# A change to a kernel

A Trainium2 kernel in raw Bass. Each change is traced through the code before it is run; then its result is given, and at the end why.

## The inputs

From the reference program:

~~~python
D_MODEL = 1024
BATCH = 1
SEQ = 256
DEPTH = 2
FOX_HEADS = 8
FOX_HEAD_DIM = 64
FOX_WIDTH = FOX_HEADS * FOX_HEAD_DIM
MLA_HEADS = 8
MLA_NOPE_DIM = 64
MLA_ROPE_DIM = 32
MLA_V_DIM = 64
MLA_WIDTH = MLA_HEADS * MLA_V_DIM
D_MIX = FOX_WIDTH + MLA_WIDTH
Q_LORA_RANK = 256
KV_LORA_RANK = 128
ROPE_THETA = 10000.0
IN_WIDTH = 3 * FOX_WIDTH + FOX_HEADS + Q_LORA_RANK + KV_LORA_RANK + MLA_ROPE_DIM
Q_BLOCK = 128
N_GROUPS = 8
EXPERTS_PER_GROUP = 4
N_EXPERTS = N_GROUPS * EXPERTS_PER_GROUP
TOP_K_IN_GROUP = 2
D_EXPERT = 256
EXPERT_BLOCK = 128
NORM_EPS = 1e-6
MIX_WIDTH = D_MODEL // 2
RET_HEAD_DIM = 128
RET_HEADS = MIX_WIDTH // RET_HEAD_DIM
RET_CHUNK = 128
ROPE_BASE = 10000.0
RWKV_HEAD_DIM = 64
RWKV_HEADS = MIX_WIDTH // RWKV_HEAD_DIM
DECAY_LORA = 64
AAA_LORA = 64
GATE_LORA = 128
CONV_WIDTH = 3
N_BRANCHES = 3
RET_COLS = 4 * MIX_WIDTH
RWKV_COLS = 3 * MIX_WIDTH + DECAY_LORA + AAA_LORA + GATE_LORA
CONV_COLS = 3 * MIX_WIDTH
N_GROUPS_2 = 4
TOP_K = 2
def setup_inputs(seed=0):
    out = dict(first_inputs(seed))
    for name, value in second_inputs(seed + 1).items():
        if name != "x":
            out[name + "_2"] = value
    return out
def setup_inputs(seed=0):
    import zlib
    import numpy as np
    out = dict(_drawn_inputs(seed))
    spreads = {}
    factors = {'q_norm': 2.889,
     'norm1_g_2': 3.206,
     'norm2_g_2': 3.994,
     'final_norm_g_2': 8.601,
     'b_ada_2': 2.672,
     'b_gate_2': 8.0,
     'ret_gn_g_2': 8.0,
     'rwkv_k_k_2': 17.804,
     'rwkv_gn_g_2': 29.979,
     'b_router_group_2': 22.755,
     'b_router_expert_2': 7.081}
    for name, (base, spread) in spreads.items():
        noise = np.random.default_rng([zlib.crc32(name.encode()), seed]).standard_normal(out[name].shape)
        drawn = base * np.exp(spread * noise) if base else spread * noise
        out[name] = __import__('jax').numpy.asarray(drawn.astype(out[name].dtype))
    for name, factor in factors.items():
        out[name] = (out[name] * factor).astype(out[name].dtype)
    return out
~~~

## The kernel

This version passes the check below. Parts that the changes do not touch are left out, as marked.

~~~python
from contextlib import ExitStack
import numpy as np
import concourse.bass as bass
from concourse import mybir
F32 = mybir.dt.float32
I32 = mybir.dt.int32
ALU = mybir.AluOpType
ACT = mybir.ActivationFunctionType
AX = mybir.AxisListType.X
P = 128
L = 2
T = 256
TT = T // P
D = 1024
KT = D // P
HEADS = 8
HD = 64
NOPE, ROPE = 64, 32
QKD = NOPE + ROPE
# ... lines 20 to 24 left out
MW = 512
MT = MW // P
RH = 4
CH = 32
NCH = P // CH
EPS, HEPS, REPS = 1e-6, 1e-5, 64e-5
BIG = 1e30
RING = 6
SLOT = 4096
UQ_N, UKV_N = HEADS * QKD, HEADS * 2 * HD
CONST = {}
def constants():
# ... lines 37 to 56 left out
    scale = np.float32(P ** -0.5)
# ... lines 58 to 67 left out
    put("inner", np.tile((np.arange(T) % CH != 0)[None, :], (P, 1)))
# ... lines 69 to 89 left out
def build(nc, dram, out):
    ctx = ExitStack()
    with ctx:
# ... lines 93 to 95 left out
        def sem(name):
            s = owners[-1].enter_context(nc.semaphore(name))
            layer_sems.append(s)
            return s
# ... lines 100 to 116 left out
        arena = sb("arena", [P, 17920])
# ... lines 118 to 122 left out
        pc = sb("pc", [P, MT, TT * NCH])
        bank = [ctx.enter_context(nc.psum_tensor(f"bank{i}", [P, 512], F32)) for i in range(8)]
        def K(name, n=P):
            a, b = CONST[name]
            return cst[0:n, a:b]
# ... lines 128 to 130 left out
        def V2(name):
            a, b = VEC2[name]
            return vec[:, a:b]
# ... lines 134 to 136 left out
        def ar(at, *shape, n=P):
            size = int(np.prod(shape))
            v = arena[0:n, at:at + size]
            if len(shape) == 2:
                v = v.rearrange("p (a b) -> p a b", a=shape[0])
            if len(shape) == 3:
                v = v.rearrange("p (a b c) -> p a b c", a=shape[0], b=shape[1])
            return v
        sets = [dict(loaded=[sem(f"w_loaded{i}_{s}") for s in range(RING)], used=sem(f"w_used{i}"), vec_in=sem(f"vec_in{i}")) for i in range(2)]
# ... lines 146 to 172 left out
        def setup():
            in_loaded = sem("in_loaded")
            s_dve = sem("setup_dve")
            angles = sem("angles_ready")
# ... lines 177 to 184 left out
            with nc.Block() as block:
# ... lines 186 to 196 left out
                def _(dve):
# ... lines 198 to 206 left out
                    flat, flat2 = ang.rearrange("p a b c -> p (a b c)"), ang2.rearrange("p a b c -> p (a b c)")
# ... lines 208 to 222 left out
                    nc.vector.tensor_scalar(flat2, flat2, -1.0, float(np.pi / 2), ALU.mult, ALU.add).then_inc(angles, 1)
# ... lines 224 to 229 left out
        def norm(tag, gain, shift, at, fetch=None, ada=None, dest=None, first_of_layer=False):
            dest = xnT if dest is None else dest
            sq = ar(at, KT, T)
            rstd = ar(at + KT * T, T)
            sums = bank[3]
            sq_ready, sum_ready, ms_ready, root_ready, rstd_ready, scaled = (
                sem(f"{tag}_{n}") for n in ("sq", "sum", "ms", "root", "rstd", "scaled"))
            sems = ada_sems("ada") if ada else None
            with nc.Block() as block:
# ... lines 239 to 243 left out
                def _(act):
                    for q in range(4):
                        nc.scalar.activation(sq[:, 2 * q:2 * q + 2, :], hT[:, 2 * q:2 * q + 2, :], ACT.Square).then_inc(sq_ready, 1)
                    act.wait_ge(ms_ready, 1)
                    nc.scalar.activation(rstd, rstd, ACT.Sqrt).then_inc(root_ready, 1)
# ... lines 249 to 255 left out
                def _(pe):
                    for k in range(KT):
                        pe.wait_ge(sq_ready, k // 2 + 1)
# ... lines 259 to 263 left out
                def _(dve):
# ... lines 265 to 267 left out
                    nc.vector.tensor_scalar(rstd, sums[:, 0:T], 1.0 / D, EPS, ALU.mult, ALU.add).then_inc(ms_ready, 1)
                    dve.wait_ge(root_ready, 1)
                    nc.vector.reciprocal(rstd, rstd).then_inc(rstd_ready, 1)
# ... lines 271 to 275 left out
                    dve.wait_ge(rstd_ready, 1)
# ... lines 277 to 289 left out
        mixT = ar(13648, KT, T)
# ... lines 291 to 340 left out
        def latents():
            sq_ready, ms_ready, root_ready, lat_ready, turned, lat_T, q_ready, kv_ready, kv_ready2, q_in_sbuf, forget_e, forget_l = (
                sem(f"lat_{n}") for n in ("sq", "ms", "root", "lat", "turned", "T", "q", "kv", "kv2", "qsb", "fe", "fl"))
            s_dve = sem("lat_dve")
            junk = ar(9552, QR)
            ss = ar(15712, 4)
# ... lines 347 to 352 left out
            with nc.Block() as block:
                @block.scalar
                def _(act):
                    for i in range(4):
                        t, lo, n = i % 2, (HEADS, HEADS + QR)[i // 2], (QR, KVR)[i // 2]
                        nc.scalar.activation(junk[:, 0:n], rest[:, t, lo:lo + n], ACT.Square, accum_out=ss[:, i:i + 1]).then_inc(sq_ready, 1)
                        act.wait_ge(sq_ready, i + 1)
                    act.wait_ge(ms_ready, 1)
                    nc.scalar.activation(ss, ss, ACT.Sqrt).then_inc(root_ready, 1)
                    act.wait_ge(forget_e, 1)
                    nc.scalar.activation(e, e, ACT.Exp, scale=-1.0).then_inc(forget_l, 1)
                    act.wait_ge(forget_l, 1)
                    nc.scalar.activation(e, e, ACT.Ln, bias=1.0).then_inc(forget_l, 1)
# ... lines 366 to 376 left out
                def _(dve):
                    then = step(dve, s_dve)
                    dve.wait_ge(sq_ready, 4)
                    nc.vector.tensor_scalar(ss[:, 0:2], ss[:, 0:2], 1.0 / QR, EPS, ALU.mult, ALU.add)
                    nc.vector.tensor_scalar(ss[:, 2:4], ss[:, 2:4], 1.0 / KVR, EPS, ALU.mult, ALU.add).then_inc(ms_ready, 1)
                    dve.wait_ge(root_ready, 1)
# ... lines 383 to 419 left out
        def turn_qk():
            turned = sem("qk_turned")
# ... lines 422 to 440 left out
        def attention():
            NH = 2 * HEADS
            COLS = P + T
            z_free, decay_ready, scores_ready, z_ready, top_ready, e_ready, r_ready, p_ready, p_turned, pT_ready, out_ready, out_taken = (
                sem(f"att_{n}") for n in ("zfree", "decay", "scores", "z", "top", "e", "r", "p", "turned", "pT", "out", "taken"))
            s_dve = sem("att_dve")
# ... lines 447 to 453 left out
            scale = (HD ** -0.5, QKD ** -0.5)
# ... lines 455 to 458 left out
            def v_of(h, t):
                return (fv if h < HEADS else vS)[:, t, HD * (h % HEADS):HD * (h % HEADS) + HD]
            with nc.Block() as block:
                @block.tensor
                def _(pe):
                    def scores(h):
# ... lines 465 to 470 left out
                        for t, (a, b) in enumerate(parts):
                            last = nc.tensor.matmul(o[:, a:b], q_of(h)[:, P * t:P * t + P], k_of(h)[:, 0:b - a], start=True, stop=not fox)
                            if fox:
                                last = nc.tensor.matmul(o[:, a:b], K("ones"), Z[h % 2][:, 0, 0:b - a], start=False, stop=t == 0)
                                if t == 1:
                                    last = nc.tensor.matmul(o[:, a + P:b], K("ones"), Z[h % 2][:, 1, P:T], start=False, stop=True)
                        last.then_inc(scores_ready, 1)
                    def turn(h):
# ... lines 479 to 481 left out
                        for i in range(3):
                            last = nc.tensor.transpose(bank[2 + h % 2][:, P * i:P * i + P], zb[h % 2][:, P * i:P * i + P], K("ident"))
                        last.then_inc(p_turned, 1)
                    def product(h):
# ... lines 486 to 488 left out
                        o = bank[4 + h // 2 % 2][HD * (h % 2):HD * (h % 2) + HD, :]
# ... lines 490 to 499 left out
                def _(dve):
                    then = step(dve, s_dve)
                    def decays(h):
                        if h >= 2:
                            dve.wait_ge(scores_ready, h - 1)
                        for s in range(TT):
                            last = nc.vector.tensor_scalar(Z[h % 2][:, s, :], K("tri")[:, T * s:T * s + T], lf[:, s, h:h + 1], -1.0 / scale[0],
                                                           ALU.mult, ALU.mult)
                        last.then_inc(decay_ready, 1)
                    def softmax(h):
# ... lines 510 to 513 left out
                        nc.vector.scalar_tensor_tensor(z, bank[h % 2][:, 0:COLS], scale[h // HEADS], K("causal"), ALU.mult, ALU.add).then_inc(z_ready, 1)
# ... lines 515 to 518 left out
                    def finish(h):
                        dve.wait_ge(e_ready, 2 * h + 2)
                        nc.vector.reciprocal(rec[h % 2], tot[h % 2]).then_inc(r_ready, 1)
# ... lines 522 to 524 left out
                    def take(j):
                        dve.wait_ge(out_ready, 2 * j + 2)
                        nc.vector.tensor_copy(mixT[:, j, :], bank[4 + j % 2][:, 0:T]).then_inc(out_taken, 1)
# ... lines 528 to 537 left out
                def _(act):
                    def exps(h):
                        act.wait_ge(top_ready, h + 1)
                        for t, (a, b) in enumerate(parts):
                            nc.scalar.activation(zb[h % 2][:, a:b], zb[h % 2][:, a:b], ACT.Exp, bias=top[h % 2][:, t:t + 1],
                                                 accum_out=tot[h % 2][:, t:t + 1]).then_inc(e_ready, 1)
                    def to_sbuf(h):
                        act.wait_ge(p_turned, h + 1)
                        if h >= 2:
                            act.wait_ge(out_ready, h - 1)
                        nc.scalar.copy(pT[h % 2], bank[2 + h % 2][:, 0:COLS]).then_inc(pT_ready, 1)
                    for i in range(NH + 1):
                        if i < NH:
                            exps(i)
# ... lines 552 to 559 stand in the diff
                @block.sync
                def _(sp):
                    for n in range(MOE1 + 4, MOE1 + 6):
# ... lines 563 to 596 stand in the diff
                                                       ALU.mult).then_inc(mix_ready, 1)
                    for n in range(4, 6):
                        dve.wait_ge(w_used(), n + 1)
                        for i in range(2):
                            j = 4 * (n - 4) + 2 * i
                            nc.vector.tensor_tensor(hT[:, j:j + 2, :], hT[:, j:j + 2, :], bank[4 + 2 * (n - 4) + i][:, :], ALU.add)
        qt, kt_, vt = (ar(1024 * i, TT, MW) for i in range(3))
        sgT = ar(3072, MT, T)
        mixed = ar(4096, 14, T)
        rT, kT, vT = (ar(4096 + 1024 * i, MT, T) for i in range(3))
        lowT = ar(7168, 2, T)
        convT = [ar(7680 + 1024 * i, MT, T) for i in range(3)]
        y_ret, y_rwkv, y_conv = (ar(10752 + 1024 * i, MT, T) for i in range(3))
# ... lines 610 to 631 left out
        c_wide = y_rwkv.rearrange("p j t -> p (j t)")[:, 0:KT * BAND].rearrange("p (k b) -> p k b", k=KT)
        c_rows = y_ret.rearrange("p (i j) t -> p i (j t)", i=2)
        def ada_sems(tag):
            return [sem(f"{tag}_{n}") for n in ("zero", "c", "taken", "turned", "mod")]
        def ada_products(pe, sems, first, count, b=0):
            cleared, c_ready, row_taken, row_turned, mod_ready = sems
            def turn(i):
                pe.wait_ge(row_taken, i + 1)
                for j in range(4):
                    last = nc.tensor.matmul(bank[b][:, 4 * i + j:4 * i + j + 1], c_rows[:, i % 2, P * j:P * j + P], K("ones")[:, 0:1], start=True, stop=True)
# ... lines 642 to 662 left out
        def ada_columns(dve, sems, at, count, i, g, b=0):
# ... lines 664 to 666 left out
            nc.vector.tensor_tensor(mod[:, cols], bank[b][:, 0:4 * count], V2("b_ada_2")[:, cols], ALU.add).then_inc(mod_ready, 1)
            dve.wait_ge(mod_ready, 1)
            nc.vector.scalar_tensor_tensor(gains[:, i, :], mod[:, 24 * i + 8:24 * i + 16], 1.0, V2(g), ALU.add, ALU.mult).then_inc(mod_ready, 1)
            dve.wait_ge(mod_ready, 2)
        def project2(l):
            s_dve = sem("p2_dve")
            before = ar(13824, 14, T)
            mu, cw = V2("rwkv_mu_2"), V2("conv_w_2")
            taken = [sem("p2_act_taken"), sem("p2_dve_taken")]
# ... lines 676 to 678 left out
            for n, d in enumerate((rT, kT, vT)):
# ... lines 680 to 685 left out
            with nc.Block() as block:
# ... lines 687 to 719 left out
                def _(dve):
# ... lines 721 to 724 left out
                    def convolve():
# ... lines 726 to 731 left out
                        for d in (1, 2):
                            for j in range(MT):
                                col = (2 - d) * MT + j
# ... lines 735 to 737 left out
                    def shift(a, b, n):
                        taken_up_to(n)
                        nc.vector.tensor_tensor(before[:, a:b, 1:T], mixed[:, a:b, 0:T - 1], mixed[:, a:b, 1:T], ALU.subtract)
# ... lines 741 to 751 left out
        def retention(l):
# ... lines 753 to 755 left out
            rot_ready, turned, qk_ready, s_ready, st_ready, o_ready, o_taken = (sem(f"ret_{n}") for n in ("rot", "turned", "qk", "s", "st", "o", "taken"))
            s_dve = sem("ret_dve")
# ... lines 758 to 765 left out
            with nc.Block() as block:
# ... lines 767 to 775 left out
                def _(dve):
                    then = step(dve, s_dve)
                    nc.vector.memset(c_wide, 0.0).then_inc(sems[0], 1)
                    cos, sin = (ret_tab[:, i].unsqueeze(2).broadcast_to([P, TT, RH, 64]) for i in range(2))
# ... lines 780 to 782 left out
                    nc.vector.tensor_tensor(qd, heads(qt[:, 1, :]), K("ret_q").unsqueeze(2).broadcast_to([P, RH, P]), ALU.mult).then_inc(rot_ready, 1)
                    nc.vector.tensor_tensor(kd, heads(kt_[:, 0, :]), K("ret_k").unsqueeze(2).broadcast_to([P, RH, P]), ALU.mult).then_inc(rot_ready, 1)
# ... lines 785 to 788 left out
                    dve.wait_ge(s_ready, 1)
                    nc.vector.tensor_copy(state, bank[7][:, :]).then_inc(st_ready, 1)
                    for t in range(TT):
                        dve.wait_ge(s_ready, t + 2)
                        nc.vector.tensor_tensor(st[t], bank[5 + t][:, :], K("ret_in"), ALU.mult).then_inc(st_ready, 1)
# ... lines 794 to 797 left out
                def _(pe):
# ... lines 799 to 801 left out
                    for i, x in enumerate(srcs):
                        for h in range(RH):
                            last = nc.tensor.transpose(bank[i][:, P * h:P * h + P], x[:, P * h:P * h + P], K("ident"))
# ... lines 805 to 807 left out
                    last.then_inc(s_ready, 1)
                    pe.wait_ge(qk_ready, 5)
                    pe.wait_ge(mod_ready, 1)
                    for t in range(TT):
                        for h in range(RH):
                            last = nc.tensor.matmul(bank[5 + t][:, P * h:P * h + P], tr[2 + t][:, h, :], tr[t][:, h, :], start=True, stop=True)
                        last.then_inc(s_ready, 1)
                    pe.wait_ge(st_ready, 3)
                    for h in range(RH):
                        for t in range(TT):
                            o = bank[h // 2][:, T * (h % 2) + P * t:T * (h % 2) + P * t + P]
                            last = nc.tensor.matmul(o, vt[:, t, P * h:P * h + P], st[t][:, h, :], start=True, stop=t == 0)
                            if t:
                                last = nc.tensor.matmul(o, state[:, h, :], tr[4][:, h, :], start=False, stop=True)
# ... lines 822 to 828 stand in the diff
                def _(pe):
                    for i in range(2):
                        nc.tensor.matmul(bank[i][:, :], K(sums), y[:, 2 * i:2 * i + 2, :], start=True, stop=True).then_inc(mean_ready, 1)
                    for i in range(2):
                        pe.wait_ge(sq_ready, i + 1)
# ... lines 834 to 845 stand in the diff
                    for i in range(2):
# ... lines 847 to 859 stand in the diff
        wT, aT, gT = (ar(7680 + 1024 * i, MT, T) for i in range(3))
        khT, ktT, cumT, icumT, exT = ar(0, MT, T), ar(1024, MT, T), ar(2048, MT, T), ar(3072, MT, T), ar(13824, MT, T)
        qrT = ar(14848, MT * TT * 2, P).rearrange("p (j t i) s -> p j t i s", j=MT, t=TT)
        bT, kdT = aT, ktT
        bonus = cumT
        Vtok, Ktok, Btok = ar(0, TT, MW), ar(3072, TT, MW), ar(7680, TT, MW)
# ... lines 866 to 899 stand in the diff
                    for i in range(3):
                        lo, hi, w, x = ((0, 64, lora_wa, lowT[:, 0, :]), (64, P, lora_wa, lowT[:, 0, :]), (0, P, lora_g, lowT[:, 1, :]))[i]
                        for j in range(MT):
                            last = nc.tensor.matmul(bank[2 * i + j // 2][:, T * (j % 2):T * (j % 2) + T], w[lo:hi, P * j:P * j + P], x[lo:hi, :], start=True, stop=True)
                        last.then_inc(lora_ready, 1)
                    pe.wait_ge(sq_ready, 1)
                    for i in range(2):
# ... lines 907 to 954 stand in the diff
                    (lambda j, t: kdT[:, j, P * t:P * t + P], Ktok), (lambda j, t: bT[:, j, P * t:P * t + P], Btok)]
            with nc.Block() as block:
                @block.tensor
                def _(pe):
                    for b in range(8):
                        for j in range(MT):
                            last = nc.tensor.transpose(bank[b][:, P * j:P * j + P], srcs[b // 2][0](j, b % 2), K("ident"))
                        last.then_inc(turned, 1)
                def take(eng, copy, t):
                    for i in range(4):
                        b = 2 * i + t
# ... lines 966 to 976 left out
        def rwkv_solve():
            mats, masked, akv_ready, x_ready, sq_done, pow_ready, x_prod, fin_ready, fin_taken, y_set = (
                sem(f"sol_{n}") for n in ("mats", "masked", "akv", "x", "sqr", "pow", "xprod", "fin", "taken", "yset"))
            s_dve = sem("sol_dve")
# ... lines 981 to 985 left out
            def part(x, h):
                return x[HD * (h % 2):HD * (h % 2) + HD]
            with nc.Block() as block:
                @block.tensor
                def _(pe):
                    for g, (t, h0) in enumerate(groups):
# ... lines 992 to 994 left out
                        for x, b0 in ((kdT, 0), (bT, 2)):
                            for i in range(4):
                                h = h0 + i
                                last = nc.tensor.matmul(bank[b0 + i % 2][:, T * (i // 2):T * (i // 2) + T], part(x, h)[:, h // 2, P * t:P * t + P],
                                                        part(qrT, h)[:, h // 2, t, :, :], start=True, stop=True)
                            last.then_inc(mats, 1)
                        for i in range(4):
                            h = h0 + i
                            last = nc.tensor.matmul(bank[(4, 7)[i % 2]][:, P * (i // 2):P * (i // 2) + P], part(qrT, h)[:, h // 2, t, 0, :], part(bT, h)[:, h // 2, P * t:P * t + P],
# ... lines 1004 to 1006 left out
                        for i in range(4):
                            h = h0 + i
                            nc.tensor.matmul(bank[5][:, HD * i:HD * i + HD], M2[:, i, 0:P], Vtok[:, t, HD * h:HD * h + HD], start=True, stop=True)
                            last = nc.tensor.matmul(bank[6][HD * (i % 2):HD * (i % 2) + HD, P * (i // 2):P * (i // 2) + P], Vtok[:, t, HD * h:HD * h + HD],
# ... lines 1011 to 1013 left out
                        for r in range(5):
                            if r == 0:
                                low = lambda i: Lm[:, i, :]
                                top = lambda i: M1[:, i, 0:P]
                            else:
                                pw = powers[(r - 1) % 2]
                                pe.wait_ge(pow_ready, 7 * g + (2 * r if r < 4 else 7))
                                low = lambda i, pw=pw: pw[:, 0, P * i:P * i + P]
                                top = lambda i, pw=pw: pw[:, 1, P * i:P * i + P]
                            if r < 4:
                                b0 = 2 * (r % 2)
                                for which in ((0, 1) if r < 3 else (1,)):
                                    for i in range(4):
                                        a, b = (top(i), low(i)) if which == 0 else (low(i), top(i))
# ... lines 1028 to 1035 left out
                        for i in range(4):
                            u = 4 * t + (h0 + i) // 2
                            rows, cols = slice(HD * (i % 2), HD * (i % 2) + HD), slice(P * (i // 2), P * (i // 2) + P)
# ... lines 1039 to 1049 left out
                def _(dve):
                    for g, (t, h0) in enumerate(groups):
# ... lines 1052 to 1060 left out
                        for i in range(2):
                            nc.vector.tensor_tensor(Lm[:, i:4:2, :], bank[(4, 7)[i]][:, 0:T].rearrange("p (a s) -> p a s", a=2),
                                                    K("after").unsqueeze(1).broadcast_to([P, 2, P]), ALU.mult).then_inc(masked, 1)
# ... lines 1064 to 1081 left out
        def rwkv_chain():
            gh_ready, gh_taken, next_ready, state_ready, y_ready, y_taken = (
                sem(f"chn_{n}") for n in ("gh", "taken", "next", "state", "y", "ytaken"))
            s_dve = sem("chn_dve")
            half_at = ((13824, 16896), (8704, 1024))
            G, H = ([ar(half_at[f][i], 2 * NCH, P).rearrange("p (q c) s -> p q c s", q=2) for f in range(2)] for i in range(2))
            S = [qrT[:, :, i, 0, :] for i in range(2)]
            y_bank, s_bank = bank[6], bank[7]
            with nc.Block() as block:
# ... lines 1091 to 1126 left out
                def _(dve):
# ... lines 1128 to 1130 left out
                    for t in range(TT):
                        if t:
                            dve.wait_ge(state_ready, NCH * t + 1)
                        for f in range(2):
# ... lines 1135 to 1141 left out
                            flat = G[f].rearrange("p q c s -> p (q c) s")
                            nc.vector.tensor_tensor(flat, flat, K("ident").unsqueeze(1).broadcast_to([P, 2 * NCH, P]), ALU.add).then_inc(gh_taken, 1)
                        dve.wait_ge(gh_taken, 2 * t + 2)
                        for c in range(NCH):
# ... lines 1146 to 1152 left out
                            nc.vector.tensor_tensor(ys, ys, y_bank[:, 0:4 * CH].rearrange("p (q s) -> p q s", q=4), ALU.add).then_inc(y_taken, 1)
        merged = ar(14848, KT, T)
        def merge(l):
            pair_ready, gate_ready, taken, s_dve = sem("mrg_pair"), sem("mrg_gate"), sem("mrg_taken"), sem("mrg_dve")
# ... lines 1157 to 1159 left out
            with nc.Block() as block:
# ... lines 1161 to 1186 left out
                def _(act):
                    for i in range(3):
                        for d in range(KT):
# ... lines 1190 to 1196 left out
                            nc.scalar.activation(sg[:, m % 4, :], bank[m % 8][:, 0:T], ACT.Sigmoid, bias=V2("b_gate_2")[:, m:m + 1]).then_inc(gate_ready, 1)
# ... lines 1198 to 1239 left out
        NQ = NE // QUAD
# ... lines 1241 to 1252 left out
        def moe(tag, feed, n0, f, wr, ng, bias_row, gate_col, after):
# ... lines 1254 to 1259 left out
            logits_ready, gs_ready, ge_ready, zs_ready, ze_ready, tok_turned, tok_taken, sel_ready, rank_ready, tables_ready = (
                sem(f"{tag}_{n}") for n in ("logits", "gs", "ge", "zs", "ze", "turned", "ttaken", "sel", "rank", "tables"))
            s_dve = sem(f"{tag}_dve")
            onehot_ready, low_gathered, high_gathered, low_taken, high_taken, silu_ready, hid_made, hid_turned, hidT_ready, gw_ready, gw_turned, gwT_ready, y1_done, y1_taken, y0_taken, sum_ready = (
                sem(f"{tag}_{n}") for n in ("onehot", "xlow", "xhigh", "xlowtaken", "xhightaken", "silu", "hid", "hidturned", "hidT", "gw", "gwturned", "gwT", "y1", "y1taken", "y0taken", "sum"))
# ... lines 1265 to 1272 left out
            most, rounds, cum = (ar(at + 600 + 8 * i, NQ) for i in range(3))
# ... lines 1274 to 1288 left out
            with nc.Block() as block:
# ... lines 1290 to 1320 left out
                def _(pe):
# ... lines 1322 to 1327 left out
                    for i, b in enumerate((6, 7, 4, 5)):
                        if i == 2:
                            pe.wait_ge(s_dve, 2)
# ... lines 1331 to 1353 left out
                    def combine(ready=None):
                        for d in range(KT):
                            last = nc.tensor.matmul(bank[d // 2][:, T * (d % 2):T * (d % 2) + T], Yw[:, P * d:P * d + P], gwT, start=False, stop=ready is not None, skip_group_check=True)
                            if ready is not None and d % 2:
                                last.then_inc(ready, 1)
# ... lines 1359 to 1417 left out
                def _(act):
# ... lines 1419 to 1426 left out
                    nc.scalar.activation(ge, gs, ACT.Exp).then_inc(ge_ready, 1)
# ... lines 1428 to 1430 left out
                    nc.scalar.activation(ez, zs, ACT.Exp).then_inc(ze_ready, 1)
                    nc.scalar.activation(d21, d21, ACT.Exp).then_inc(ze_ready, 1)
                    act.wait_ge(tok_taken, 4)
                    nc.scalar.copy(spare[:, 0:1], K("zeros")[:, 0:1]).then_inc(y1_taken, 1)
# ... lines 1435 to 1452 left out
                def _(dve):
                    then = step(dve, s_dve)
                    def slots_of(ranks):
                        return nc.vector.tensor_tensor(onehot.rearrange("p t (e s) -> p t e s", e=QUAD), iota.unsqueeze(1).unsqueeze(1).broadcast_to([P, TT, QUAD, WIN]),
                                                       ranks.rearrange("p (t e) -> p t e", t=TT).unsqueeze(3).broadcast_to([P, TT, QUAD, WIN]), ALU.is_equal).then_inc(onehot_ready, 1)
                    def weigh(gates):
                        return nc.vector.tensor_tensor(gw.rearrange("p t (e s) -> p t e s", e=QUAD), onehot.rearrange("p t (e s) -> p t e s", e=QUAD),
                                                       gates.rearrange("p (t e) -> p t e", t=TT).unsqueeze(3).broadcast_to([P, TT, QUAD, WIN]), ALU.mult).then_inc(gw_ready, 1)
# ... lines 1461 to 1469 left out
                    nc.vector.tensor_tensor(gs, g, gtop.broadcast_to([P, TT, ng]), ALU.subtract).then_inc(gs_ready, 1)
# ... lines 1471 to 1477 left out
                    nc.vector.tensor_tensor(sel, z, v8[:, :, 1:2].broadcast_to([P, TT, NE]), ALU.is_ge).then_inc(sel_ready, 1)
                    nc.vector.tensor_tensor(zs, z, v8[:, :, 0:1].broadcast_to([P, TT, NE]), ALU.subtract).then_inc(zs_ready, 1)
                    nc.vector.tensor_tensor(d21, v8[:, :, 1:2], v8[:, :, 0:1], ALU.subtract).then_inc(zs_ready, 1)
# ... lines 1481 to 1603 left out
        stored = sem("out_stored")
# ... lines 1605 to 1620 left out
def by_rows(w):
    l, ne, k, n = w.shape
    kk = SLOT // (4 * n)
# ... lines 1624 to 1627 left out
def layouts(i):
# ... lines 1629 to 1651 left out
    lora = np.concatenate([i["rwkv_w_lora_2"], i["rwkv_a_lora_2"]], 1)
# ... lines 1653 to 1666 left out
~~~

## The check

Each version is built for the chip and then run in the instruction-level simulator with its race detector on. The run must end, and the outputs must be finite and agree with the reference within bounds. A version can fail by a data race, a semaphore race, a deadlock, NaN or inf, wrong values, a read of memory that it has not written, or a refusal by the build. The simulator fills memory that was never written with NaN and refuses most reads of bytes that still belong to an earlier tile.

## Change 1, to the kernel above

~~~diff
--- before.py
+++ after.py
@@ -552,8 +552,8 @@
                         if i >= 1:
                             to_sbuf(i - 1)
         def head_rms_out(l):
-            sq_ready, sums_ready, ms_ready, root_ready, rstd_ready, mix_ready = (
-                sem(f"mix_{n}") for n in ("sq", "sums", "ms", "root", "rstd", "ready"))
+            sq_ready, sums_ready, log_ready, rstd_ready, mix_ready = (
+                sem(f"mix_{n}") for n in ("sq", "sums", "log", "rstd", "ready"))
             sq = ar(5456, KT, T)
             gain = vec[:, VEC1["fox_out_norm"][0]:VEC1["mla_out_norm"][1]]
             with nc.Block() as block:
@@ -563,34 +563,32 @@
                         load(sp, n, moe1_chunk(l, n))
                 @block.scalar
                 def _(act):
+                    nc.scalar.preload_act_table_set("natural_log_exp_and_others")
                     for b in range(4):
-                        nc.scalar.activation(sq[:, 2 * b:2 * b + 2, :], mixT[:, 2 * b:2 * b + 2, :], ACT.Square).then_inc(sq_ready, 1)
-                    for b in range(4):
-                        act.wait_ge(ms_ready, b + 1)
-                        nc.scalar.activation(sq[:, 2 * b:2 * b + 2, :], sq[:, 2 * b:2 * b + 2, :], ACT.Sqrt).then_inc(root_ready, 1)
+                        act.wait_ge(sums_ready, b + 1)
+                        nc.scalar.activation(sq[:, 2 * b:2 * b + 2, :], bank[b][:, :].rearrange("p (a t) -> p a t", a=2), ACT.Ln, scale=1.0 / HD, bias=EPS).then_inc(log_ready, 1)
+                        act.wait_ge(log_ready, b + 1)
+                        nc.scalar.activation(sq[:, 2 * b:2 * b + 2, :], sq[:, 2 * b:2 * b + 2, :], ACT.Exp, scale=-0.5).then_inc(rstd_ready, 1)
                 @block.tensor
                 def _(pe):
                     for b in range(4):
                         pe.wait_ge(sq_ready, b + 1)
                         nc.tensor.matmul(bank[b][:, :], K("blk64"), sq[:, 2 * b:2 * b + 2, :], start=True, stop=True).then_inc(sums_ready, 1)
-                    pe.wait_ge(mix_ready, KT)
                     for n in range(4, 6):
                         arrived(pe, n)
                         w = chunk(n, KT, MW)
                         for j in range(4):
                             b = 4 + 2 * (n - 4) + j // 2
                             for k in range(KT):
+                                if n == 4 and j == 0:
+                                    pe.wait_ge(mix_ready, k + 1)
                                 last = nc.tensor.matmul(bank[b][:, T * (j % 2):T * (j % 2) + T], w[:, k, P * j:P * j + P], mixT[:, k, :],
                                                         start=k == 0, stop=k == KT - 1)
                         last.then_inc(w_used(), 1)
                 @block.vector
                 def _(dve):
                     for b in range(4):
-                        dve.wait_ge(sums_ready, b + 1)
-                        nc.vector.tensor_scalar(sq[:, 2 * b:2 * b + 2, :], bank[b][:, :], 1.0 / HD, EPS, ALU.mult, ALU.add).then_inc(ms_ready, 1)
-                    for b in range(4):
-                        dve.wait_ge(root_ready, b + 1)
-                        nc.vector.reciprocal(sq[:, 2 * b:2 * b + 2, :], sq[:, 2 * b:2 * b + 2, :]).then_inc(rstd_ready, 1)
+                        nc.vector.tensor_tensor(sq[:, 2 * b:2 * b + 2, :], mixT[:, 2 * b:2 * b + 2, :], mixT[:, 2 * b:2 * b + 2, :], ALU.mult).then_inc(sq_ready, 1)
                     for j in range(KT):
                         dve.wait_ge(rstd_ready, j // 2 + 1)
                         nc.vector.scalar_tensor_tensor(mixT[:, j, :], mixT[:, j, :], gain[:, j:j + 1], sq[:, j, :], ALU.mult,
@@ -822,7 +820,7 @@
                         if h % 2:
                             last.then_inc(o_ready, 1)
         def head_norm(tag, y, sq, sums, n, eps, gain, finish):
-            mean_ready, flat, sq_ready, var_ready, ms_ready, root_ready = (sem(f"{tag}_{x}") for x in ("mean", "flat", "sq", "var", "ms", "root"))
+            mean_ready, flat, sq_ready, var_ready, log_ready, rstd_ready = (sem(f"{tag}_{x}") for x in ("mean", "flat", "sq", "var", "log", "rstd"))
             s_dve = sem(f"{tag}_dve")
             with nc.Block() as block:
                 @block.tensor
@@ -834,12 +832,15 @@
                         nc.tensor.matmul(bank[2 + i][:, :], K(sums), sq[:, 2 * i:2 * i + 2, :], start=True, stop=True).then_inc(var_ready, 1)
                 @block.scalar
                 def _(act):
+                    nc.scalar.preload_act_table_set("natural_log_exp_and_others")
                     for i in range(2):
                         act.wait_ge(flat, i + 1)
                         nc.scalar.activation(sq[:, 2 * i:2 * i + 2, :], y[:, 2 * i:2 * i + 2, :], ACT.Square).then_inc(sq_ready, 1)
                     for i in range(2):
-                        act.wait_ge(ms_ready, i + 1)
-                        nc.scalar.activation(sq[:, 2 * i:2 * i + 2, :], sq[:, 2 * i:2 * i + 2, :], ACT.Sqrt).then_inc(root_ready, 1)
+                        act.wait_ge(var_ready, i + 1)
+                        nc.scalar.activation(sq[:, 2 * i:2 * i + 2, :], bank[2 + i][:, :].rearrange("p (a t) -> p a t", a=2), ACT.Ln, scale=1.0 / n, bias=eps).then_inc(log_ready, 1)
+                        act.wait_ge(log_ready, i + 1)
+                        nc.scalar.activation(sq[:, 2 * i:2 * i + 2, :], sq[:, 2 * i:2 * i + 2, :], ACT.Exp, scale=-0.5).then_inc(rstd_ready, 1)
                 @block.vector
                 def _(dve):
                     then = step(dve, s_dve)
@@ -847,13 +848,8 @@
                         dve.wait_ge(mean_ready, i + 1)
                         nc.vector.scalar_tensor_tensor(y[:, 2 * i:2 * i + 2, :], bank[i][:, :].rearrange("p (a t) -> p a t", a=2), -1.0 / n,
                                                        y[:, 2 * i:2 * i + 2, :], ALU.mult, ALU.add).then_inc(flat, 1)
-                    for i in range(2):
-                        dve.wait_ge(var_ready, i + 1)
-                        nc.vector.tensor_scalar(sq[:, 2 * i:2 * i + 2, :], bank[2 + i][:, :], 1.0 / n, eps, ALU.mult, ALU.add).then_inc(ms_ready, 1)
-                    for i in range(2):
-                        dve.wait_ge(root_ready, i + 1)
-                        then(nc.vector.reciprocal(sq[:, 2 * i:2 * i + 2, :], sq[:, 2 * i:2 * i + 2, :]))
                     for j in range(MT):
+                        dve.wait_ge(rstd_ready, j // 2 + 1)
                         last = nc.vector.scalar_tensor_tensor(y[:, j, :], y[:, j, :], gain[:, j:j + 1], sq[:, j, :], ALU.mult, ALU.mult)
                     then(last)
                     finish(then)
@@ -866,34 +862,43 @@
         X = ar(4096, TT * 4, 2 * P)
         X5 = X.rearrange("p q (w i d) -> p q w i d", w=2, i=2)
         def rwkv_inputs():
-            low_ready, lora_ready, w_ready, a_ready, kk_ready, sq_ready, ss_ready, ms_ready, root_ready, rk_ready, rk_sum, kt_ready = (
-                sem(f"wkv_{n}") for n in ("low", "lora", "w", "a", "kk", "sq", "ss", "ms", "root", "rk", "rksum", "kt"))
-            s_dve, s_act = sem("wkv_dve"), sem("wkv_act")
-            d0, d1 = ar(14848, MT, T), ar(15872, MT, T)
-            sq = ar(16896, MT, T)
-            def wide(name):
-                return K(name).unsqueeze(1).broadcast_to([P, MT, T])
+            low_ready, lora_ready, s_ready, a_ready, kk_ready, sq_ready, ss_ready, ms_ready, log_ready, kn_ready, cum_ready, ex_in, rk_ready, rk_sum = (
+                sem(f"wkv_{n}") for n in ("low", "lora", "s", "a", "kk", "sq", "ss", "ms", "log", "kn", "cum", "exin", "rk", "rksum"))
+            s_dve = sem("wkv_dve")
+            sumT, sq = ar(15872, MT, T), ar(16896, MT, T)
+            rkT = wT
+            decay = float(np.exp(-0.5))
+            inner = ar(14848, MT, T)
+            flat = lambda x: x.rearrange("p j t -> p (j t)")
+            by_tile = lambda x: x.rearrange("p j (t s) -> p j t s", t=TT)
             with nc.Block() as block:
                 @block.scalar
                 def _(act):
+                    nc.scalar.preload_act_table(ACT.Sigmoid)
                     nc.scalar.activation(lowT[0:64, 0, :], lowT[0:64, 0, :], ACT.Tanh).then_inc(low_ready, 1)
                     nc.scalar.activation(lowT[:, 1, :], lowT[:, 1, :], ACT.Sigmoid).then_inc(low_ready, 1)
+                    act.wait_ge(kk_ready, 1)
+                    nc.scalar.activation(sq, khT, ACT.Square).then_inc(sq_ready, 1)
                     for j in range(MT):
                         act.wait_ge(lora_ready, 1)
-                        nc.scalar.activation(wT[:, j, :], bank[j // 2][:, T * (j % 2):T * (j % 2) + T], ACT.Sigmoid, bias=V2("rwkv_w0_2")[:, j:j + 1]).then_inc(s_act, 1)
+                        nc.scalar.activation(wT[:, j, :], bank[j // 2][:, T * (j % 2):T * (j % 2) + T], ACT.Sigmoid, bias=V2("rwkv_w0_2")[:, j:j + 1]).then_inc(s_ready, 1)
                     for j in range(MT):
                         act.wait_ge(lora_ready, 2)
                         nc.scalar.activation(aT[:, j, :], bank[2 + j // 2][:, T * (j % 2):T * (j % 2) + T], ACT.Sigmoid, bias=V2("rwkv_a0_2")[:, j:j + 1]).then_inc(a_ready, 1)
-                    act.wait_ge(s_act, 4)
-                    nc.scalar.activation(wT, wT, ACT.Exp, scale=-float(np.exp(-0.5))).then_inc(w_ready, 1)
+                    nc.scalar.preload_act_table_set("natural_log_exp_and_others")
+                    for i in range(2):
+                        act.wait_ge(ms_ready, i + 1)
+                        nc.scalar.activation(sq[:, 2 * i:2 * i + 2, :], sq[:, 2 * i:2 * i + 2, :], ACT.Ln).then_inc(log_ready, 1)
+                    act.wait_ge(log_ready, 2)
+                    nc.scalar.activation(sq, sq, ACT.Exp, scale=-0.5).then_inc(kn_ready, 1)
+                    act.wait_ge(ex_in, 1)
+                    nc.scalar.activation(cumT, sumT, ACT.Exp, scale=-decay).then_inc(cum_ready, 1)
+                    act.wait_ge(ex_in, 2)
+                    nc.scalar.activation(exT, exT, ACT.Exp, scale=-decay).then_inc(cum_ready, 1)
+                    nc.scalar.activation(icumT, sumT, ACT.Exp, scale=decay).then_inc(cum_ready, 1)
                     act.wait_ge(lora_ready, 3)
                     for i in range(2):
                         nc.scalar.copy(gT[:, 2 * i:2 * i + 2, :], bank[4 + i][:, :])
-                    act.wait_ge(kk_ready, 1)
-                    nc.scalar.activation(sq, khT, ACT.Square).then_inc(sq_ready, 1)
-                    for i in range(2):
-                        act.wait_ge(ms_ready, i + 1)
-                        nc.scalar.activation(sq[:, 2 * i:2 * i + 2, :], sq[:, 2 * i:2 * i + 2, :], ACT.Sqrt).then_inc(root_ready, 1)
                 @block.tensor
                 def _(pe):
                     pe.wait_ge(low_ready, 2)
@@ -907,48 +912,44 @@
                         nc.tensor.matmul(bank[6 + i][:, :], K("blk64"), sq[:, 2 * i:2 * i + 2, :], start=True, stop=True).then_inc(ss_ready, 1)
                     pe.wait_ge(rk_ready, 1)
                     for i in range(2):
-                        nc.tensor.matmul(bank[6 + i][:, :], K("blk64"), d0[:, 2 * i:2 * i + 2, :], start=True, stop=True).then_inc(rk_sum, 1)
+                        nc.tensor.matmul(bank[6 + i][:, :], K("blk64"), rkT[:, 2 * i:2 * i + 2, :], start=True, stop=True).then_inc(rk_sum, 1)
                 @block.vector
                 def _(dve):
                     then = step(dve, s_dve)
                     for j in range(MT):
                         last = nc.vector.tensor_scalar(khT[:, j, :], kT[:, j, :], V2("rwkv_k_k_2")[:, j:j + 1], None, ALU.mult)
                     last.then_inc(kk_ready, 1)
-                    for j in range(MT):
-                        dve.wait_ge(a_ready, j + 1)
-                        then(nc.vector.tensor_scalar(ktT[:, j, :], aT[:, j, :], -1.0, V2("rwkv_k_a_2")[:, j:j + 1], ALU.add, ALU.mult))
-                    then(nc.vector.scalar_tensor_tensor(ktT, ktT, 1.0, kT, ALU.add, ALU.mult))
-                    dve.wait_ge(w_ready, 1)
-                    nc.vector.tensor_tensor(d0, wT, wide("inner"), ALU.mult)
-                    then(nc.vector.tensor_tensor(d1, wT, wide("start"), ALU.mult))
-                    flat = lambda x: x.rearrange("p j t -> p (j t)")
-                    then(nc.vector.tensor_tensor_scan(flat(cumT), flat(d0), flat(d1), 0.0, ALU.mult, ALU.add))
-                    nc.vector.memset(exT[:, :, 0:1], 1.0)
-                    then(nc.vector.tensor_tensor(exT[:, :, 1:T], cumT[:, :, 0:T - 1], wide("inner")[:, :, 1:T], ALU.mult))
-                    then(nc.vector.tensor_tensor(exT[:, :, 1:T], exT[:, :, 1:T], wide("start")[:, :, 1:T], ALU.add))
-                    nc.vector.reciprocal(icumT, cumT)
-                    nc.vector.tensor_copy(pc[:], cumT.rearrange("p j (c s) -> p j c s", s=CH)[:, :, :, CH - 1])
-                    for j in range(MT):
-                        last = nc.vector.scalar_tensor_tensor(d0[:, j, :], rT[:, j, :], V2("rwkv_r_k_2")[:, j:j + 1], ktT[:, j, :], ALU.mult, ALU.mult)
+                    then(nc.vector.tensor_copy(inner, K("inner").unsqueeze(1).broadcast_to([P, MT, T])))
                     for i in range(2):
                         dve.wait_ge(ss_ready, i + 1)
                         nc.vector.tensor_scalar(sq[:, 2 * i:2 * i + 2, :], bank[6 + i][:, :], 1e-12, None, ALU.max).then_inc(ms_ready, 1)
-                    for i in range(2):
-                        dve.wait_ge(root_ready, i + 1)
-                        then(nc.vector.reciprocal(sq[:, 2 * i:2 * i + 2, :], sq[:, 2 * i:2 * i + 2, :]))
-                    nc.vector.tensor_tensor(khT, khT, sq, ALU.mult).then_inc(rk_ready, 1)
-                    dve.wait_ge(rk_ready, 1)
-                    nc.vector.tensor_tensor(rT, rT, cumT, ALU.mult)
-                    nc.vector.tensor_tensor(exT, exT, khT, ALU.mult)
+                    dve.wait_ge(s_ready, MT)
+                    nc.vector.tensor_tensor_scan(flat(sumT), flat(inner), flat(wT), 0.0, ALU.mult, ALU.add).then_inc(ex_in, 1)
+                    dve.wait_ge(ex_in, 1)
+                    nc.vector.tensor_tensor(exT, sumT, wT, ALU.subtract).then_inc(ex_in, 1)
+                    for j in range(MT):
+                        dve.wait_ge(a_ready, j + 1)
+                        last = nc.vector.tensor_scalar(ktT[:, j, :], aT[:, j, :], -1.0, V2("rwkv_k_a_2")[:, j:j + 1], ALU.add, ALU.mult)
+                    then(last)
+                    then(nc.vector.scalar_tensor_tensor(ktT, ktT, 1.0, kT, ALU.add, ALU.mult))
+                    dve.wait_ge(ex_in, 2)
+                    for j in range(MT):
+                        last = nc.vector.scalar_tensor_tensor(rkT[:, j, :], rT[:, j, :], V2("rwkv_r_k_2")[:, j:j + 1], ktT[:, j, :], ALU.mult, ALU.mult)
+                    last.then_inc(rk_ready, 1)
+                    dve.wait_ge(kn_ready, 1)
+                    then(nc.vector.tensor_tensor(khT, khT, sq, ALU.mult))
                     then(nc.vector.tensor_tensor(aT, aT, khT, ALU.mult))
+                    dve.wait_ge(cum_ready, 1)
+                    nc.vector.tensor_copy(pc[:], cumT.rearrange("p j (c s) -> p j c s", s=CH)[:, :, :, CH - 1])
+                    then(nc.vector.tensor_tensor(qrT[:, :, :, 1, :], by_tile(rT), by_tile(cumT), ALU.mult))
+                    dve.wait_ge(cum_ready, 2)
+                    nc.vector.tensor_tensor(qrT[:, :, :, 0, :], by_tile(exT), by_tile(khT), ALU.mult)
+                    dve.wait_ge(cum_ready, 3)
                     nc.vector.tensor_tensor(bT, aT, icumT, ALU.mult)
-                    then(nc.vector.tensor_tensor(kdT, ktT, icumT, ALU.mult))
+                    nc.vector.tensor_tensor(kdT, ktT, icumT, ALU.mult)
                     for i in range(2):
                         dve.wait_ge(rk_sum, i + 1)
-                        then(nc.vector.tensor_tensor(bonus[:, 2 * i:2 * i + 2, :], vT[:, 2 * i:2 * i + 2, :], bank[6 + i][:, :].rearrange("p (a t) -> p a t", a=2), ALU.mult))
-                    for t in range(TT):
-                        nc.vector.tensor_copy(qrT[:, :, t, 0, :], exT[:, :, P * t:P * t + P])
-                        nc.vector.tensor_copy(qrT[:, :, t, 1, :], rT[:, :, P * t:P * t + P])
+                        nc.vector.tensor_tensor(bonus[:, 2 * i:2 * i + 2, :], vT[:, 2 * i:2 * i + 2, :], bank[6 + i][:, :].rearrange("p (a t) -> p a t", a=2), ALU.mult)
         def rwkv_turn():
             turned = sem("wkvt_turned")
             srcs = [(lambda j, t: qrT[:, j, t, 0, :], None), (lambda j, t: vT[:, j, P * t:P * t + P], Vtok),
~~~

### Trace

1. Hunks in diff order.
 - `head_rms_out` semaphores: `ms` and `root` go, `log` comes.
 - `head_rms_out` body: squares move to the vector engine. Scalar does Ln from `bank[0..3]` and Exp in `sq`. The `mix_ready` wait moves into the first product loop.
 - `head_norm` semaphores: `log_ready` and `rstd_ready` replace `ms` and `root`.
 - `head_norm` scalar: Ln from `bank[2 + i]`, then Exp in `sq`.
 - `head_norm` vector: tensor_scalar and reciprocal go, and a `rstd_ready` wait is added per `j`.
 - `rwkv_inputs`: new `inner`, `sumT`, `rkT = wT`. The decay product becomes a sum, followed by three Exps. `exT`, `cumT`, `icumT` and `qrT` get new writers.
 - `rwkv_inputs` tensor: the second `blk64` product reads `rkT`.

2. `head_rms_out`, squares. Trip b=0: vector writes `sq[:, 0:2]`, sq_ready=1; tensor waits for 1, writes `bank[0]`, sums_ready=1; scalar waits for 1 and overwrites `sq[:, 0:2]`. Could scalar overwrite what tensor still reads? No: sums_ready is attached to that matmul. b=3 has the same form with 4. Scalar reads bank b while tensor may write bank b+1, a different bank. Ln to Exp on one engine is covered by `act.wait_ge(log_ready, b + 1)`.

3. The moved wait. For n=4, j=0, k=0..7 tensor waits for mix_ready 1..8, and `mixT[:, k, :]` is written by increment k+1. From j=1 on all eight have been seen. The vector engine rewrites `mixT[:, j]` after rstd_ready j//2+1, which follows its own squares through sq, sums and log. Output banks 4 to 7 are disjoint from 0 to 3. This hunk is ordered.

4. Values: exp(-0.5 ln(s/HD + EPS)) is the inverse root, and vector formerly multiplied by 1/sqrt. They agree. An ACTIVATE takes scale and bias as immediates or pointers per the Trainium skill's "ScalarE: Activation LUTs", and Ln and Exp share the named set. How the builder lowers a float bias of EPS is not printed, so nothing rests on it.

5. `head_norm`. i=0: flat=1, Square into sq, sq_ready=1, product in `bank[2]`, var_ready=1, Ln, log_ready=1, Exp, rstd_ready=1. Vector j=0,1 wait for 1 and j=2,3 for 2. Does its read of `y` follow its own earlier write of `y`? The chain flat, Square, var, log, rstd carries that. The old waits on `ms_ready` and `root_ready` go with their producers.

6. `rwkv_inputs` addresses, in floats per partition: khT 0-1024, ktT 1024-2048, cumT 2048-3072, icumT 3072-4096, rT/kT/vT 4096-7168, wT 7680-8704, aT 8704-9728, gT 9728-10752, exT 13824-14848, inner 14848-15872, sumT 15872-16896, sq 16896-17920. qrT spans 4·2·2·128=2048, hence 14848-16896. It covers both `inner` and `sumT`. The arena of 17920 is not exceeded.

7. Scan: `inner` is zero at each 32nd column, so sumT restarts at wT there. `exT = sumT - wT` is the exclusive sum. Vector waits for s_ready 4 before the scan and ex_in 1 before the subtraction. Values: a chunk sum is below 32, times 0.6065 gives 19.4, so the positive Exp stays finite. The floor 1e-12 becomes 1e-6 after the root, as before.

8. `rkT = wT`: written after `dve.wait_ge(ex_in, 2)`, so scan and subtraction have finished with wT; scalar's last write to it precedes s_ready 4. Tensor reads it after rk_ready 1. Banks 6 and 7: vector read them for the floor before rk_ready, and the bonus read follows rk_sum. `sq` slices are overwritten only after ss_ready i+1. khT is rewritten after kn_ready, which follows the Square.

9. Is anything still reading `sumT` when qrT is first written? Scalar order: kn_ready; ex_in≥1, `activation(cumT, sumT, ...)` gives cum_ready 1; ex_in≥2, exT Exp gives 2; `nc.scalar.activation(icumT, sumT, ACT.Exp, scale=decay)` reads sumT and gives 3. Vector: `dve.wait_ge(cum_ready, 1)`, the pc copy, then `tensor_tensor(qrT[:, :, :, 1, :], ...)`. The j step of qrT is 512: j=0 writes 14976-15104 and 15232-15360; j=2 starts at 14848+1024=15872, so with i=1 it writes 16000-16128 and 16256-16384, and j=3 writes 16512-16640 and 16768-16896. All of these j=2,3 columns lie in sumT.

10. Can another wait order them? Vector's last preceding waits on scalar's increments are kn_ready 1 and cum_ready 1, both raised before the icumT Exp begins. Scalar's only later waits are ex_in 2, long met, and lora_ready. Neither side waits for the other. The `i=0` write waits only for cum_ready 2, again ahead of the icumT read's end; its j=2 part writes 15872-16000, also in sumT. `dve.wait_ge(cum_ready, 3)` stands after both writes. The engines run independently except through semaphores, as the Trainium skill's architecture page says, so the read and writes are unordered.

11. Remaining places: `bonus = cumT` is written after the vector reads of cumT. bT and kdT wait for cum_ready 3. `inner` under qrT is safe, since the scan ended by ex_in 1. The gT copies read banks 4 and 5, which no one else uses then.

12. Weighing: steps 2 to 5 order their accesses; steps 9 and 10 leave the scalar read of sumT against the vector write into qrT columns 15872-16896 with no semaphore, on every schedule. Corrupted `icumT` would follow by value, but the race detector should meet the unordered pair first. The forecast is a data race in `rwkv_inputs`.

Verdict before the run: it fails with a data race (chance of passing: 5 in 100).

### Result

The version failed with a data race.

~~~text
RaceCondition: Single-core race (core 0)
WRITE(arena) without proper synchronization with prior op READ(arena) which is Activation instruction #341, but this WRITE is only synchronized with Activation instructions through #339.
Prior Instruction I-5316 : ACT Activation out=[dt.float32@arena_set+3072:[[17920, 128], [1, 1024]]] in=[dt.float32@arena_set+15872:[[17920, 128], [1, 1024]], 0, 0.6065306597126334, 0] func=ActivationFunctionType.Exp  update:S[wkv_cum]++1
Current Instruction I-5380 : DVE TensorTensor out=[dt.float32@arena_set+14976:[[17920, 128], [256, 8], [1, 128]]] in=[dt.float32@arena_set+4096:[[17920, 128], [1, 1024]], dt.float32@arena_set+2048:[[17920, 128], [1, 1024]]] op=AluOpType.mult  update:S[wkv_dve]++1
~~~

## Trying a fix

Steps 9 and 10 found it: I-5316 is the `icumT` Exp reading `sumT` at 15872, and I-5380 is the `qrT` write for `i=1`, starting at 14976. A repair needs `cum_ready` 3 before that write; the `i=0` write is then covered too.

~~~diff
--- before.py
+++ after.py
@@ -942,4 +942,5 @@
                     dve.wait_ge(cum_ready, 1)
                     nc.vector.tensor_copy(pc[:], cumT.rearrange("p j (c s) -> p j c s", s=CH)[:, :, :, CH - 1])
+                    dve.wait_ge(cum_ready, 3)
                     then(nc.vector.tensor_tensor(qrT[:, :, :, 1, :], by_tile(rT), by_tile(cumT), ALU.mult))
                     dve.wait_ge(cum_ready, 2)
~~~

The third `cum_ready` increment is attached to the last read of `sumT`, so both `qrT` writes now follow it. No deadlock arises: the three Exps need only `kn_ready`'s producer and `ex_in` 2, all earlier on the vector engine. The later waits for 2 and 3 are redundant and harmless. What remains is a hidden fault in a later block, such as `head_norm`, or a value outside bounds; both look unlikely. Chance of passing: 90 in 100.

The patched version passed the check.

The run confirms that the patched version passes the check, not that each hunk is sound alone; it was not run on a chip. The added wait cures the fault for both `qrT` writes. It gives up the overlap of the `i=1` write with the `exT` and `icumT` Exps, and of the `i=0` write, which already waited for `cum_ready` 2, with the `icumT` Exp. "A repair needs `cum_ready` 3" is too strong, since scratch outside `qrT` would also do, given room for it. "all earlier on the vector engine" is false of `kn_ready`: scalar's own Exp raises it.

## Why change 1 failed

The rule, in the message, is that a write must be synchronized with the earlier read of the same bytes. Before the change, vector made `icumT` by reciprocal from `cumT`, and its copies into `qrT` came last, after the `rk_sum` waits; no scalar read of those bytes was open.

A chip could be harmed (not run): the Trainium skill's architecture page says engines run in parallel and synchronize only through semaphores, so `icumT` could be computed from overwritten sums.

The trace in hindsight. The forecast was right. Step 9, followed by step 10, decided it, and the address sums of steps 6 and 9 recount correctly. Step 4 left open how a float bias of EPS is lowered; the patched version keeps those lines and passes, which settles it for this check.

To carry over. When a change gives scratch data an address under a later output, find the last read of the scratch on another engine and check that some wait before the first overlapping write, direct or through other engines, can pass only once that read has completed. A wait for an earlier count of the same semaphore is not enough by itself.
